# A change to a kernel

A Trainium2 kernel in raw Bass. Each change is traced through the code before it is run; then its result is given, and at the end why.

## The inputs

From the reference program:

~~~python
D_MODEL = 1024
BATCH = 1
SEQ = 256
DEPTH = 2
GRID_W = 64
CTX_LEN = 256
N_MIXERS = 3
N_MOD = 9
FFN_HIDDEN = 256 * ((8 * D_MODEL + 767) // 768)
FFN_RESIDUAL = 0.5
DN_HEAD_DIM = 128
DN_HEADS = D_MODEL // DN_HEAD_DIM
DN_CONV = 5
DN_CHUNK = 64
SWA_HEAD_DIM = 64
SWA_HEADS = D_MODEL // SWA_HEAD_DIM
SWA_KV_HEADS = SWA_HEADS // 4
WINDOW = 128
ATTN_BLOCK = 128
RET_HEADS = 4
RET_QK_DIM = D_MODEL // RET_HEADS
RET_V_DIM = 2 * RET_QK_DIM
RET_CHUNK = 128
ROPE_BASE = 10000.0
EPS = 1e-6
DEPTH_2 = 1
MEM_LEN = 256
NEG_INF = -1e30
CONV_DIM = D_MODEL
CONV_KERNEL = 31
SSD_INNER = 2 * D_MODEL
SSD_HEAD_DIM = 64
SSD_HEADS = SSD_INNER // SSD_HEAD_DIM
SSD_GROUPS = 4
SSD_STATE = 128
SSD_CONV = 4
SSD_CHUNK = 128
SSD_XBC = SSD_INNER + 2 * SSD_GROUPS * SSD_STATE
ATTN_HEADS = 16
ATTN_KV_HEADS = 4
ATTN_HEAD_DIM = 64
ATTN_DIM = ATTN_HEADS * ATTN_HEAD_DIM
ATTN_KV_DIM = ATTN_KV_HEADS * ATTN_HEAD_DIM
ATTN_WINDOW = 128
REL_BUCKETS = 32
REL_MAX_DIST = 128
XATTN_HEADS = 4
def setup_inputs(seed=0):
    out = dict(first_inputs(seed))
    for name, value in second_inputs(seed + 1).items():
        if name != "x":
            out[name + "_2"] = value
    return out
def setup_inputs(seed=0):
    import zlib
    import numpy as np
    out = dict(_drawn_inputs(seed))
    spreads = {}
    factors = {'norm_g': 5.744,
     'dn_o_gain': 8.0,
     'swa_q_gain': 8.0,
     'swa_k_gain': 8.0,
     'swa_sink': 8.0,
     'rel_table_2': 28.777,
     'norm_mix_2': 4.604,
     'gate_bias_2': 31.88,
     'conv_dw_b_2': 31.827,
     'conv_ln_g_2': 39.525,
     'conv_ln_b_2': 184.73,
     'ssd_conv_b_2': 32.759,
     'ssd_D_2': 200.0,
     'ssd_norm_g_2': 30.564,
     'attn_q_norm_2': 8.0,
     'attn_k_norm_2': 8.0,
     'attn_sinks_2': 200.0,
     'norm_xattn_2': 8.0,
     'norm_mem_2': 8.0,
     'xattn_q_norm_2': 8.0,
     'xattn_k_norm_2': 8.0,
     'norm_mlp_2': 14.176}
    for name, (base, spread) in spreads.items():
        noise = np.random.default_rng([zlib.crc32(name.encode()), seed]).standard_normal(out[name].shape)
        drawn = base * np.exp(spread * noise) if base else spread * noise
        out[name] = __import__('jax').numpy.asarray(drawn.astype(out[name].dtype))
    for name, factor in factors.items():
        out[name] = (out[name] * factor).astype(out[name].dtype)
    return out
~~~

## The kernel

This version passes the check below. Parts that the changes do not touch are left out, as marked.

~~~python
from contextlib import ExitStack
import concourse.bass as bass
from concourse import mybir
F32 = mybir.dt.float32
F32R = mybir.dt.float32r
ACT = mybir.ActivationFunctionType
ALU = mybir.AluOpType
AX_X = mybir.AxisListType.X
P = 128
D = 1024
KT = D // P
CTX, LAT = 256, 256
TOK = CTX + LAT
# ... lines 14 to 21 left out
CHUNKS = TOK // P
BLK, SMALL = 32, 5
# ... lines 24 to 30 left out
    def mark(self, *names):
        self.count += 1
        for name in names:
            assert self.steps.setdefault(name, self.count) == self.count, f"two steps are called {name}"
        return self.sem, 1
    def after(self, *name):
        if name not in self.steps:
            assert not self.counted, f"nothing makes {name}"
            return self.sem, 1
        return self.sem, self.steps[name]
# ... lines 41 to 75 left out
        self.PE, self.AC, self.DV, self.PO = (
            Progress(sem(name), steps.setdefault(name, {}), counted)
            for name in ("pe_done", "act_done", "dve_done", "pool_done"))
# ... lines 79 to 88 left out
        self.B = [ctx.enter_context(nc.psum_tensor(f"bank{b}", [P, BANK], F32)) for b in range(4)]
        self.upper = ctx.enter_context(nc.psum_tensor("upper_banks", [P, 4 * BANK], F32))
        self.B += [self.upper[:, b * BANK:(b + 1) * BANK] for b in range(4)]
        self.C = {}
# ... lines 93 to 101 left out
        self.mod, self.scale, self.gate = f("mod", 288), f("scale", 2, 3, 16), f("gate", 2, 3, 16)
        self.rms, self.rr = f("rms", 96), f("rr", 96)
# ... lines 104 to 112 left out
        at = self.at
# ... lines 114 to 119 left out
        self.sil, self.sq = f("silus", 120, 2, TOK), f("squares", 120, 2, TOK)
# ... lines 121 to 140 left out
        self.vnew, self.vnd, self.S = ([f(f"dn_{n}{d}", 120 + m + .5 * d, P) for d in range(2)] for m, n in enumerate(("vnew", "vnd", "state")))
        self.osq, self.ostat = f("dn_osq", 124, TOK), f("dn_ostat", 123, 32)
        self.rope, self.window = f("rope", 124, 2, LAT), f("window", 126, 2, TOK)
# ... lines 144 to 146 left out
        self.rt1, self.cols1 = f("swa_turned", 88, 2, TOK), f("swa_cols", 115, 2, 8, 4)
# ... lines 148 to 162 left out
        self.cme, self.st = f("ssd_cme", 10, 3, 2, P), f("ssd_st", 15, 2, P)
# ... lines 164 to 167 left out
        self.xsq = f("cross_squares", 116, 2, LAT)
        self.mem, self.mem_hi, self.mem_lo = f("mem", 64, KT, LAT), r("mem_hi", 72, KT, LAT), r("mem_lo", 48, KT, LAT)
        self.xk, self.xv, self.xq = f("cross_k", 88, KT, LAT), f("cross_v", 96, 2, D), f("cross_q", 24, KT, LAT)
        self.xo_hi, self.xo_lo = r("cross_o_hi", 32, KT, LAT), r("cross_o_lo", 40, KT, LAT)
        self.xsc, self.xpt, self.xcols = f("cross_scores", 108, 4, 256), f("cross_pt", 112, 2, 256), f("cross_cols", 114, 4, 8)
        self.mh_hi, self.mh_lo = r("hidden2_hi", 24, 4 * KT, LAT), r("hidden2_lo", 56, 4 * KT, LAT)
        self.relu, self.square = f("relus", 88, 4, LAT), f("relu_squares", 92, 4, LAT)
# ... lines 175 to 198 left out
    u, at = k.F.base[stream] + tile // per, tile % per * width
# ... lines 200 to 202 left out
def linear(k, pe, st, stream, n_tiles, depth, x, tokens, freed, ready=None, first=1, beside=None, banks=4):
# ... lines 204 to 207 left out
        mm = three(nc, k.B[n % banks][:, 0:tokens], w, x(d), d == 0, d == depth - 1)
# ... lines 209 to 236 left out
def linear_halves(k, pe, st, stream, n_tiles, depth, x, freed, norm, beside=None):
# ... lines 238 to 241 left out
        mm = three(nc, k.B[n][:, half_tokens(c)], w, [a[:, half_tokens(c)] for a in x(d)], d == 0 and c == 0, d == depth - 1)
# ... lines 243 to 297 left out
        src = k.sqs if n is None else k.sq[:, n % 2]
        for at in (2 * c, 2 * c + 1):
# ... lines 300 to 306 left out
    for at in (2 * c, 2 * c + 1):
        mm = k.nc.tensor.transpose(ck(k.B[5], at), k.rr[:, at:at + 1].to_broadcast([P, P]), k.C["ident"])
    mm.then_inc(*k.PE.mark((norm, "spread", c)))
def out_halves_pe(k, pe, st, stream, depth, x, freed, ready, norm, first=1):
    late = LATE[norm]
    linear(k, pe, st, stream, late[0], depth, x, TOK, freed, ready, first=first)
# ... lines 313 to 322 left out
    for at, (n, c, d) in enumerate(back):
# ... lines 324 to 333 left out
    mm = three(k.nc, late_bank(k, norm, n, c), w, [a[:, half_tokens(c)] for a in x(d)], d == 0 and n == LATE[norm][0], d == depth - 1)
# ... lines 335 to 341 left out
def late_act(k, act, norm, stream, parts):
    late, base = LATE[norm], k.F.base[stream]
    rms = lambda c: slice(2 * c, 2 * c + 2)
    def square(n, c):
        act.wait_ge(*k.DV.after(norm, "ev", n, c))
        if c == 0:
            act.wait_ge(*k.DV.after(norm, "sum", n - 2))
        k.nc.scalar.activation(k.sq[:, n % 2, half_tokens(c)], k.X[:, n, half_tokens(c)], ACT.Square).then_inc(*k.AC.mark((norm, "sq", n, c)))
# ... lines 350 to 353 left out
    def high(d, c):
        act.wait_ge(*k.DV.after(norm, "scaled", d, c))
        k.nc.scalar.activation(k.n_hi[:, d, half_tokens(c)], scaled_at(k, d), ACT.Identity,
                               bias=parts[c][3](d)).then_inc(*k.AC.mark((norm, "hi", d, c)))
# ... lines 358 to 380 left out
def late_dve(k, dve, st, norm, gate, parts):
# ... lines 382 to 387 left out
    def inverse(c):
        dve.wait_ge(*k.AC.after(norm, "rms", c))
        r = slice(2 * c, 2 * c + 2)
        nc.vector.reciprocal(k.rr[:, r], k.rms[:, r]).then_inc(*k.DV.mark((norm, "r", c)))
# ... lines 392 to 437 left out
        mm = nc.tensor.matmul(k.B[7][:, 8 * m:8 * m + 8], k.pieces[:, m * P:(m + 1) * P], k.C["sel"], start=True, stop=True)
# ... lines 439 to 451 left out
    at = slice(4 * u - 12, 4 * u + 4)
# ... lines 453 to 480 left out
    first = a if p == 0 else min(rows_until(st, p - 2) + ROW_LANDS - 1 if p >= 2 else a + ROW_LANDS - 1, b)
# ... lines 482 to 508 left out
def stat_pe(k, pe, st, d, tokens, bank=4):
    pe.wait_ge(*k.AC.after(st, "sq", d))
    for c in range(tokens // P):
        mm = k.nc.tensor.matmul(ck(k.B[bank], c), k.sq[:, d % 2, c * P:(c + 1) * P], k.C["ones"],
                                start=d == 0 and c == 0, stop=d == KT - 1, skip_group_check=True)
    mm.then_inc(*k.PE.mark((st, "stat", d)))
def busy_pe(k, n, bank=6):
    for _ in range(n):
        k.nc.tensor.matmul(k.B[bank][:, 0:256], k.C["ident"], k.C["cond_pack"][:, 0:256], start=True, stop=True)
def sums_pe(k, pe, st, tokens):
    for last, src in ((0, k.sqs), (1, k.sq[:, (KT - 1) % 2])):
# ... lines 520 to 523 left out
        if not last and st not in QUIET:
            busy_pe(k, 1)
    mm.then_inc(*k.PE.mark((st, "stat", KT - 1)))
def sums_act(k, act, st, d, src, ready):
# ... lines 528 to 531 left out
    to = k.sq[:, d % 2, 0:tokens] if d else k.sqs[:, 0:tokens]
# ... lines 533 to 539 left out
def rms_act(k, act, st, tokens, bank=4):
# ... lines 541 to 545 left out
def spread_pe(k, pe, st, tokens, bank=5):
    if st not in QUIET:
# ... lines 548 to 550 left out
        mm = k.nc.tensor.transpose(k.B[bank][:, c * P:(c + 1) * P], k.rr[:, c:c + 1].to_broadcast([P, P]), k.C["ident"])
    mm.then_inc(*k.PE.mark((st, "spread")))
    if st not in QUIET:
        busy_pe(k, BUSY[tokens])
BUSY = {TOK: 7, LAT: 4}
def norm_act(k, act, st, work, hi, parts):
    for d in range(KT):
        for n, (a, b, scale, shift) in enumerate(parts):
            act.wait_ge(*k.DV.after(st, "scaled", d, n))
            k.nc.scalar.activation(hi(d)[:, a:b], work(d)[:, a:b], ACT.Identity,
                                   bias=shift(d) if shift else 0.0).then_inc(*k.AC.mark((st, "hi", d, n)))
# ... lines 562 to 565 left out
def norm_scaled_dve(k, dve, st, d, src, work, parts, bank=5):
    if d == 0:
        dve.wait_ge(*k.PE.after(st, "spread"))
    for n, (a, b, scale, shift) in enumerate(parts):
# ... lines 570 to 572 left out
    for n, (a, b, scale, shift) in enumerate(parts):
# ... lines 574 to 581 left out
        if d and st in MODULATED:
# ... lines 583 to 587 left out
    if st in MODULATED:
# ... lines 589 to 593 left out
def modulated(k, l, n, first=0):
# ... lines 595 to 633 left out
        if st in ROWS:
# ... lines 635 to 645 left out
def out_pe(k, pe, st, stream, depth, x, tokens, freed, ready, stat=None, first=1, beside=None, late=False):
    def after(n):
        if beside is not None:
            beside(n)
    linear(k, pe, st, stream, KT, depth, x, tokens, freed, ready, first=first, beside=after)
    if stat and not late:
        sums_pe(k, pe, stat, tokens)
def out_act(k, act, st, stream, depth, tokens, stat=None, first=1):
# ... lines 654 to 657 left out
def out_dve(k, dve, st, tokens, gate=None, stat=None):
    nc = k.nc
    first = TOK - tokens
# ... lines 661 to 667 left out
            nc.vector.tensor_tensor(x, x, k.B[n % 4][:, 0:tokens], ALU.add).then_inc(*k.DV.mark((st, "ev", n)))
# ... lines 669 to 674 left out
    if stat in LATE:
# ... lines 676 to 686 left out
    nc, st = k.nc, "dn"
# ... lines 688 to 704 left out
                mm = nc.tensor.transpose(k.B[5][:, c * 32:(c + 1) * 32], k.abt[0:32, c * P:(c + 1) * P], k.C["ident"][0:32, 0:32])
# ... lines 706 to 724 left out
    nc, st = k.nc, "dn"
    B, dg, tmp = k.B, k.dg, k.ab_tmp
# ... lines 727 to 783 left out
    nc, st = k.nc, "dn"
    B, dg, tmp, C = k.B, k.dg, k.ab_tmp, k.C
# ... lines 786 to 823 left out
        mm = k.nc.tensor.matmul(ck(bank, c), lhs[:, c, :], rhs[:, c, :], start=True, stop=True)
# ... lines 825 to 834 left out
        for rows, to in which:
# ... lines 836 to 840 left out
        mm = k.nc.tensor.matmul(bank[to, c * 64:c * 64 + 64], lhs(c), rhs(c), start=True, stop=True)
# ... lines 842 to 844 left out
        mm = k.nc.tensor.transpose(ck(bank, c), src(c), k.C["ident"])
# ... lines 846 to 862 left out
    for bank, rhs, name, d in ((k.B[6], kh, "kk", 0), (k.B[7], qh, "kq", 1)):
# ... lines 864 to 908 left out
        mm = nc.tensor.matmul(ck(k.B[2 + d], c), k.Y[d][:, c, :], k.vtok[i % 2][:, c, :], start=c == 0, stop=True,
                              skip_group_check=True)
# ... lines 911 to 983 left out
def heads_pool(k, pool):
    nc = k.nc
    ident = k.level[:, 2 * SMALL, :].unsqueeze(1).to_broadcast([P, CHUNKS, BLK])
# ... lines 987 to 1027 left out
def heads_act(k, act):
# ... lines 1029 to 1045 left out
    def ys(i, d):
# ... lines 1047 to 1050 left out
        for c in range(CHUNKS):
            nc.scalar.activation(k.ps[d][:, c, :], k.Y[d][:, c, :], ACT.Identity,
                                 scale=column(dg["eg_neg"], (d * 4 + c) * 8 + i)).then_inc(*k.AC.mark(*([("head", i, "ys", d)] if c == 3 else [])))
# ... lines 1054 to 1072 left out
    for i in range(DN_HEADS + 1):
        levels, after = i < DN_HEADS, i + 1 < DN_HEADS
        for s in range(1, LAST + 1):
# ... lines 1076 to 1093 left out
            if t is not None and t < CHUNKS - 1:
                for d in range(2):
# ... lines 1096 to 1101 left out
                    nc.scalar.activation(k.vnd[d][:], k.vnew[d][:], ACT.Identity,
                                         scale=column(dg["ekd"], (d * 4 + c) * 8 + i - 1)).then_inc(*k.AC.mark(("head", i - 1, "vnd", t, d)))
# ... lines 1104 to 1259 left out
HEAD = 64
# ... lines 1261 to 1269 left out
def small_stat_pe(k, pe, st, name, n, chunks, sel, bank, at):
    if name == "q":
        pe.wait_ge(*(k.AC.after(st, "q rms", n - 1) if n else k.AC.after(st, "k rms", 1)))
    pe.wait_ge(*k.AC.after(st, name + " sq", n))
    for c in range(chunks):
        mm = k.nc.tensor.matmul(k.B[bank][:, at + 2 * c:at + 2 * c + 2], k.sq[:, n % 2, c * P:(c + 1) * P], sel,
                                start=True, stop=True)
    mm.then_inc(*k.PE.mark((st, name + " stat", n)))
def small_spread_pe(k, pe, st, name, n, chunks, bank, col, to):
# ... lines 1279 to 1283 left out
    mm.then_inc(*k.PE.mark((st, name + " spread", n)))
def window_project_pe(k, pe, w, norm, before):
    nc, st, x = k.nc, w.st, w.x
    kt, qt = w.n_tokens // P, LAT // P
    sel = k.C["sel64"]
    def key_norm(n):
        small_stat_pe(k, pe, st, "k", n, kt, sel, 4, 8 * n)
    def key_spread(n):
        if n:
            pe.wait_ge(*k.DV.after(st, "k normed", n - 1))
# ... lines 1294 to 1329 left out
    def turn(n):
        pe.wait_ge(*k.DV.after(st, "k normed", n))
        if n:
# ... lines 1333 to 1343 stand in the diff
        if w.rope and 1 <= n < 3:
            if n == 1:
# ... lines 1346 to 1356 stand in the diff
    def q_spread(n):
        if n == 0:
            pe.wait_ge(*k.DV.after(st, "k normed", 1))
        if n:
            pe.wait_ge(*k.DV.after(st, "q normed", n - 1))
# ... lines 1362 to 1374 stand in the diff
    def square(name, n, tile):
        tokens = tile.shape[-1]
        if name == "k" or n >= 2:
            if name == "q" or n >= 2:
# ... lines 1379 to 1385 stand in the diff
        scale, eps = (1.0 / HEAD, "eps") if name == "k" else (1.0, "eps_width")
        nc.scalar.activation(k.rms[:, at:at + width], k.B[4][:, at:at + width], ACT.Sqrt, scale=scale,
                             bias=k.C[eps]).then_inc(*k.AC.mark((st, name + " rms", n)))
    feed_act(k, act, k.F.ahead(w.streams[0], 2 * KT))
    for n in range(2):
        act.wait_ge(*k.PE.after(st + " k", "acc", n))
        nc.scalar.activation(w.keys[:, n, :], k.B[n][:, 0:w.n_tokens], ACT.Copy).then_inc(*k.AC.mark((st, "k", n)))
        square("k", n, w.keys[:, n, :])
# ... lines 1394 to 1396 left out
    for c in range(kt):
        act.wait_ge(*k.PE.after(st, "v"))
        nc.scalar.activation(w.v[:, c, :], k.B[w.vbank + c // 2][:, c % 2 * 256:c % 2 * 256 + 256], ACT.Copy).then_inc(*k.AC.mark((st, "v", c)))
# ... lines 1400 to 1407 stand in the diff
            band_act(k, act)
    root("q", KT - 1, 16 + 4 * (KT - 1), 2 * qt)
def window_project_dve(k, dve, w, fill=lambda n: None):
    nc, st, C = k.nc, w.st, k.C
    kt, qt = w.n_tokens // P, LAT // P
    def inverse(name, n, at, width):
        dve.wait_ge(*k.AC.after(st, name + " rms", n))
        nc.vector.reciprocal(k.rr[:, at:at + width], k.rms[:, at:at + width]).then_inc(*k.DV.mark((st, name + " r", n)))
# ... lines 1416 to 1429 stand in the diff
        dve.wait_ge(k.rope_landed, 32)
    for n in range(KT + 3):
# ... lines 1432 to 1445 stand in the diff
    return a, b, (b - a) // P
def half(t, hh):
    return t[hh * HEAD:(hh + 1) * HEAD]
def blk(b):
    return slice(b * P, (b + 1) * P)
def window_heads_pe(k, pe, w):
    nc, st = k.nc, w.st
    q_done = "q roped" if w.rope else "q normed"
    def scores(n, b):
# ... lines 1455 to 1459 left out
        for hh in range(2):
            x = 2 * b + hh
            if n:
                pe.wait_ge(*k.DV.after(st, "max", n - 1, x))
            nc.tensor.matmul(k.B[x][:, 0:e - a], half(w.q, hh)[:, n, blk(b)], half(w.keys, hh)[:, n // 4, a:e], start=True,
                             stop=True).then_inc(*k.PE.mark((st, "score", n, x)))
    def turned(n, x):
# ... lines 1467 to 1470 left out
        for t in range(kt):
            mm = nc.tensor.transpose(k.B[4 + x % 2][:, blk(t)], w.sc[:, n % 2, x, blk(t)], k.C["ident"])
        mm.then_inc(*k.PE.mark((st, "pT", n, x)))
# ... lines 1474 to 1479 stand in the diff
            pe.wait_ge(*k.DV.after("conv", CONV_APART))
        for hh in range(2):
            pe.wait_ge(*k.AC.after(st, "pt", n, 2 * b + hh))
        for t in range(kt):
            for hh in range(2):
                at = (2 * (n // 4) + hh) * HEAD
                mm = nc.tensor.matmul(half(k.B[6 + n % 2], hh)[:, blk(b)], w.v[:, a // P + t, at:at + HEAD], w.pt[:, 2 * b + hh, blk(t)],
# ... lines 1487 to 1493 stand in the diff
        turned(n, 1)
        scores(n + 1, 1)
# ... lines 1496 to 1500 left out
def window_heads_act(k, act, w):
    nc, st = k.nc, w.st
    nm, sums, es, tot, rt, sk = ([w.cols[:, p, m, :] for p in range(2)] for m in range(6))
    def exp(n, x):
# ... lines 1505 to 1508 left out
        s = w.sc[:, n % 2, x, 0:b - a]
        nc.scalar.activation(s, s, ACT.Exp, scale=-1.0, bias=nm[n % 2][:, x:x + 1],
                             accum_out=sums[n % 2][:, x:x + 1]).then_inc(*k.AC.mark((st, "exp", n, x)))
    def sink(n):
# ... lines 1513 to 1515 left out
        nc.scalar.activation(es[n % 2], sk[n % 2], ACT.Exp).then_inc(*k.AC.mark((st, "es", n)))
    def copy_p(n, x):
# ... lines 1518 to 1523 left out
        nc.scalar.activation(w.pt[:, x, 0:b - a], k.B[4 + x % 2][:, 0:b - a], ACT.Copy).then_inc(*k.AC.mark((st, "pt", n, x)))
    def out_high(n):
# ... lines 1526 to 1528 left out
        nc.scalar.activation(w.o_hi[:, n, :], k.B[6 + n % 2][:, 0:LAT], ACT.Copy).then_inc(*k.AC.mark((st, "o hi", n)))
# ... lines 1530 to 1543 left out
def window_heads_dve(k, dve, w, mask):
    nc, st = k.nc, w.st
    nm, sums, es, tot, rt, sk = ([w.cols[:, p, m, :] for p in range(2)] for m in range(6))
    def maximum(n, x):
        if n >= KT:
            return
        hh, b = COMBOS[x]
        a, e, kt = keys_of(w, x)
# ... lines 1552 to 1558 stand in the diff
        a, e, kt = keys_of(w, x)
        s = w.sc[:, n % 2, x, 0:e - a]
        nc.vector.tensor_scalar(s, s, rt[n % 2][:, x:x + 1], None, ALU.mult).then_inc(*k.DV.mark((st, "p", n, x)))
# ... lines 1562 to 1564 left out
        dve.wait_ge(*k.AC.after(st, "o hi", n))
        nc.vector.tensor_tensor(w.o_lo[:, n, :], k.B[6 + n % 2][:, 0:LAT], w.o_hi[:, n, :].bitcast(F32), ALU.subtract).then_inc(*k.DV.mark((st, "o lo", n)))
# ... lines 1567 to 1572 stand in the diff
        maximum(n, 3)
        dve.wait_ge(*k.DV.after(st, "max", n, 3))
        nc.vector.tensor_tensor(sk[p].rearrange("p (b h) -> p b h", b=2), nm[p].rearrange("p (b h) -> p b h", b=2),
                                w.sink[:, 2 * n:2 * n + 2].unsqueeze(1).to_broadcast([P, 2, 2]), ALU.subtract).then_inc(*k.DV.mark((st, "sk", n)))
# ... lines 1577 to 1579 left out
        nc.vector.tensor_tensor(tot[p], sums[p], es[p], ALU.add).then_inc(*k.DV.mark((st, "tot", n)))
        dve.wait_ge(*k.DV.after(st, "tot", n))
        nc.vector.reciprocal(rt[p], tot[p]).then_inc(*k.DV.mark((st, "rt", n)))
# ... lines 1583 to 1606 left out
def long_conv(k, dve):
    nc, w = k.nc, k.C["conv_dw_w"]
    for at in range(KT):
# ... lines 1610 to 1614 left out
        nc.vector.tensor_scalar(y, x, w[:, at, CONV - 1:CONV], k.C["conv_dw_b"][:, at:at + 1], ALU.mult,
                                ALU.add).then_inc(*k.DV.mark(("conv", at, CONV - 1)))
        yield
        for j in reversed(range(CONV - 1)):
            a = CONV - 1 - j
            dve.wait_ge(*k.DV.after("conv", at, j + 1))
            nc.vector.scalar_tensor_tensor(y[:, a:LAT], x[:, 0:LAT - a], w[:, at, j:j + 1], y[:, a:LAT], ALU.mult,
                                           ALU.add).then_inc(*k.DV.mark(("conv", at, j)))
# ... lines 1623 to 1648 left out
def gates_act(k, act):
    for n in range(24):
        feed_act(k, act, k.F.ahead("w_gate", (n + 1) * KT))
        act.wait_ge(*k.PE.after("gates", "acc", n))
        k.nc.scalar.activation(k.gates[:, n, :], k.B[n % 4][:, 0:LAT], ACT.Sigmoid,
                               bias=k.C["gate_bias"][:, n:n + 1]).then_inc(*k.AC.mark(("gates", "ev", n)))
# ... lines 1655 to 1689 left out
def beside_dve(k, dve, j):
    bank = k.B[2][:, 0:LAT]
# ... lines 1692 to 1742 left out
def xbc_act(k, act):
# ... lines 1744 to 1747 left out
    for n in range(24):
# ... lines 1749 to 1766 left out
        if 13 <= n < 17:
            for d in (2 * n - 26, 2 * n - 25):
                act.wait_ge(*k.DV.after("ln", "normed", d))
                nc.scalar.activation(k.cv[:, d, :], k.cv[:, d, :], ACT.Silu, scale=k.C["conv_ln_g"][:, d:d + 1],
                                     bias=k.C["conv_ln_b"][:, d:d + 1]).then_inc(*k.AC.mark(("ln", "silu", d)))
# ... lines 1772 to 1897 left out
def ssd_heads_act(k, act):
    nc, sg = k.nc, k.sg
    def first(j):
# ... lines 1901 to 1905 left out
        for x, (hh, c) in enumerate(SSD_COMBOS):
            col = c * 32 + 2 * j + hh
            at = c * P + hh * 64
            nc.scalar.activation(k.xdt[:, j % 3, c, hh, :], k.B[3 + j % 2][:, at:at + 64], ACT.Identity,
                                 scale=sg["dt"][:, col:col + 1]).then_inc(*k.AC.mark(*([("ssd", "xdt", j)] if x == 3 else [])))
# ... lines 1911 to 1919 left out
    def square(j):
        act.wait_ge(*k.PO.after("ssd", "y2", j))
        if j >= 2:
            act.wait_ge(*k.PE.after("ssd", "stat", j - 2))
        nc.scalar.activation(k.sq[:, j % 2, 0:LAT], k.z2[:, j, :], ACT.Square).then_inc(*k.AC.mark(("ssd", "sq", j)))
# ... lines 1925 to 2077 left out
def mix_pe(k, pe):
    out_pe(k, pe, "mix", "w_mix", KT, both2(k), LAT, lambda n: k.DV.after("mix", "ev", n - 4) if n >= 4 else k.AC.after("cross k", "ev", 4 + n),
           lambda d: k.PO.after("merged", "lo", d), stat="norm xattn", first=4, late=True,
           beside=lambda n: cross_stat_pe(k, pe, "cross k", KT - 6 + n) if n in (4, 5) else None)
def cross_vq_pe(k, pe):
# ... lines 2083 to 2097 left out
            if names:
                mm.then_inc(*k.PE.mark(*names))
# ... lines 2100 to 2112 stand in the diff
    if st == "cross q" and n == 0:
        pe.wait_ge(*k.AC.after("cross k", "rms"))
    for c in range(2):
# ... lines 2116 to 2154 stand in the diff
        act.wait_ge(*k.PE.after("cross v", e))
        for c in range(2):
# ... lines 2157 to 2180 stand in the diff
            mm = nc.tensor.matmul(k.B[x % 4][:, 0:256], k.xq[:, 2 * h + e, blk(b)], k.xk[:, 2 * h + e, :], start=e == 0, stop=e == 1)
        mm.then_inc(*k.PE.mark(("cross", "score", x)))
    def turned(x):
# ... lines 2184 to 2186 left out
        for t in range(2):
            mm = nc.tensor.transpose(k.B[4 + x % 2][:, blk(t)], k.xsc[:, x % 4, blk(t)], k.C["ident"])
        mm.then_inc(*k.PE.mark(("cross", "pT", x)))
    def output(x):
        h, b = CROSS[x]
# ... lines 2192 to 2194 left out
        for e in range(2):
            for t in range(2):
# ... lines 2197 to 2204 stand in the diff
        if x:
            output(x - 1)
        if x + 4 < 8:
            score(x + 4)
def cross_heads_act(k, act):
    nc = k.nc
    mx, nm, sums, rt = (k.xcols[:, n, :] for n in range(4))
    for x in range(10):
        if x < 8:
# ... lines 2214 to 2220 stand in the diff
            act.wait_ge(*k.PE.after("cross", "pT", y))
            if y >= 2:
                act.wait_ge(*k.PE.after("cross", "o", y - 2))
            nc.scalar.activation(k.xpt[:, y % 2, :], k.B[4 + y % 2][:, 0:256], ACT.Copy).then_inc(*k.AC.mark(("cross", "pt", y)))
        if x >= 2:
            y = x - 2
            h, b = CROSS[y]
            act.wait_ge(*k.PE.after("cross", "o", y))
            nc.scalar.activation(k.xo_hi[:, 2 * h:2 * h + 2, blk(b)], k.B[6 + y % 2][:, 0:256].rearrange("p (e t) -> p e t", e=2),
                                 ACT.Copy).then_inc(*k.AC.mark(("cross", "o hi", y)))
def cross_heads_dve(k, dve):
# ... lines 2232 to 2241 stand in the diff
        nc.vector.tensor_tensor(k.xo_lo[:, 2 * h:2 * h + 2, blk(b)], k.B[6 + y % 2][:, 0:256].rearrange("p (e t) -> p e t", e=2),
                                k.xo_hi[:, 2 * h:2 * h + 2, blk(b)].bitcast(F32), ALU.subtract).then_inc(*k.DV.mark(("cross", "o lo", y)))
    for x in range(2):
        maximum(x)
    for x in range(10):
        if x < 8:
            dve.wait_ge(*k.AC.after("cross", "exp", x))
            nc.vector.reciprocal(rt[:, x:x + 1], sums[:, x:x + 1]).then_inc(*k.DV.mark(("cross", "rt", x)))
            dve.wait_ge(*k.DV.after("cross", "rt", x))
            nc.vector.tensor_scalar(k.xsc[:, x % 4, :], k.xsc[:, x % 4, :], rt[:, x:x + 1], None, ALU.mult).then_inc(*k.DV.mark(("cross", "p", x)))
# ... lines 2252 to 2255 left out
def mlp2_pe(k, pe):
    freed = lambda n: k.DV.after("up2", "square", n - 8) if n >= 8 else None
    linear(k, pe, "up2", "w_mlp_up", 4 * KT, KT, both2(k), LAT, freed, norm_ready(k, "norm mlp"), first=4, banks=8)
    out_pe(k, pe, "down2", "w_mlp_down", 4 * KT, lambda d: (k.mh_hi[:, d, :], k.mh_lo[:, d, :]), LAT,
           lambda n: k.DV.after("down2", "ev", n - 4) if n >= 4 else k.DV.after("up2", "square", 4 * KT - 8 + n),
           lambda d: k.DV.after("up2", "lo", max(d, 4 * KT - 5)) if d == 0 or d > 4 * KT - 5 else None)
def mlp2_act(k, act):
    nc = k.nc
    def high(n):
        act.wait_ge(*k.DV.after("up2", "square", n))
        nc.scalar.activation(k.mh_hi[:, n, :], k.square[:, n % 4, :], ACT.Copy).then_inc(*k.AC.mark(("up2", "hi", n)))
    for n in range(4 * KT):
        feed_act(k, act, k.F.ahead("w_mlp_up", max(n + 1, 4) * KT))
        act.wait_ge(*k.PE.after("up2", "acc", n))
        if n >= 4:
            act.wait_ge(*k.DV.after("up2", "square", n - 4))
# ... lines 2272 to 2276 left out
def mlp2_dve(k, dve):
    nc = k.nc
    def low(n):
        dve.wait_ge(*k.AC.after("up2", "hi", n))
        nc.vector.tensor_tensor(k.mh_lo[:, n, :], k.square[:, n % 4, :], k.mh_hi[:, n, :].bitcast(F32), ALU.subtract).then_inc(*k.DV.mark(("up2", "lo", n)))
    for n in range(4 * KT):
# ... lines 2283 to 2285 left out
        nc.vector.tensor_tensor(k.square[:, n % 4, :], k.relu[:, n % 4, :], k.B[n % 8][:, 0:LAT], ALU.mult).then_inc(*k.DV.mark(("up2", "square", n)))
# ... lines 2287 to 2353 left out
def start_dve(k, dve):
    src, work, hi, lo = first_norm(k, TOK)
# ... lines 2356 to 2406 left out
def norm_of_act(k, act, st, tokens, where, parts):
    src, work, hi, lo = where
# ... lines 2409 to 2447 left out
def norm_of_dve(k, dve, st, tokens, where, parts):
    src, work, hi, lo = where
    norm_dve(k, dve, st, src, work, hi, lo, tokens, parts)
def dve_program(k, dve):
# ... lines 2452 to 2479 left out
    xbc_dve(k, dve)
    ssd_heads_dve(k, dve)
# ... lines 2482 to 2489 stand in the diff
    mlp2_dve(k, dve)
def pool_program(k, pool):
    norm = lambda st, where: norm_pool(k, pool, st, *where[1:])
# ... lines 2493 to 2522 left out
def sp_program(k, sp, out):
# ... lines 2524 to 2531 left out
    def rope():
        sp.wait_ge(*k.DV.after("ada mod", ROWS["mlp10"][1] // KT - 1))
        sp.dma_start(k.rope[:], dram["late_rope"]).then_inc(k.rope_landed, 16)
        sp.dma_start(k.window[:], dram["late_window"]).then_inc(k.rope_landed, 16)
# ... lines 2536 to 2608 left out
def shape_constants(c, t):
# ... lines 2610 to 2620 left out
    c["ident"] = np.eye(P, dtype=f)
    c["ones"] = np.ones((P, P), f)
    c["eps"] = np.full((P, 1), EPS, f)
    c["sel"] = (np.arange(P)[:, None] // 32 * 2 + np.arange(P)[:, None] % 32 - np.where(np.arange(P)[:, None] % 32 < 2, 0, 99) == np.arange(8)[None, :]).astype(f)
    c["sel64"] = (np.arange(P)[:, None] // HEAD == np.arange(2)[None, :]).astype(f)
    c["until"] = np.stack([a.astype(f) for a in ahead], 1)
    c["behind"] = np.stack([np.where(a, f(0), f(-1e30)) for a in ahead], 1)
    c["eps_width"] = np.full((P, 1), EPS * HEAD, f)
    c["eps_xattn"] = np.full((P, 1), EPS * 256, f)
    t["late_level"] = np.tile(np.stack([a.astype(f) for a in level], 1), (P // BLK, 1, 1))
    rot = np.zeros((P, P), f)
    for m in range(P):
        rot[(m + 32, m) if m % HEAD < 32 else (m - 32, m)] = -1 if m % HEAD < 32 else 1
    c["rot"] = rot
    n = np.arange(LAT)
    inv = (f(10000.0) ** (-np.arange(16, dtype=f) / f(16))).astype(f)
# ... lines 2637 to 2643 stand in the diff
    bucket = np.where(dist < 16, np.maximum(dist, 0), np.minimum(large, 31))
    band = np.where((dist >= 0) & (dist < 128), f(0), f(-1e30))
# ... lines 2646 to 2721 left out
~~~

## The check

Each version is built for the chip and then run in the instruction-level simulator with its race detector on. The run must end, and the outputs must be finite and agree with the reference within bounds. A version can fail by a data race, a semaphore race, a deadlock, NaN or inf, wrong values, a read of memory that it has not written, or a refusal by the build. The simulator fills memory that was never written with NaN and refuses most reads of bytes that still belong to an earlier tile.

## Change 1, to the kernel above

~~~diff
--- before.py
+++ after.py
@@ -1333,11 +1333,6 @@
             pe.wait_ge(*k.DV.after(st, "k roped", n - 1))
         nc.tensor.matmul(k.B[7][:, 0:LAT], k.C["rot"], w.keys[:, n, w.first:w.first + LAT], start=True,
                          stop=True).then_inc(*k.PE.mark((st, "k rot", n)))
-    def q_turn(n):
-        pe.wait_ge(*k.DV.after(st, "q normed", n))
-        if n:
-            pe.wait_ge(*k.DV.after(st, "q roped", n - 1))
-        nc.tensor.matmul(k.B[6][:, 0:LAT], k.C["rot"], w.q[:, n, :], start=True, stop=True).then_inc(*k.PE.mark((st, "q rot", n)))
     def beside(n):
         if n < 2:
             key_spread(n)
@@ -1346,11 +1341,11 @@
                 pe.wait_ge(*k.AC.after(st, "v", kt - 1))
             turn(n - 1)
         if n >= 1:
-            small_stat_pe(k, pe, st, "q", n - 1, qt, sel, 4, 16 + 4 * (n - 1))
-        if n >= 2:
+            query_stat_pe(k, pe, w, n - 1)
+        if n >= 2 and not w.rope:
             q_spread(n - 2)
-        if w.rope and n >= 3:
-            q_turn(n - 3)
+        if n >= 1 and w.rope:
+            query_turn_pe(k, pe, w, n - 1)
         if w.rope and n == 5:
             pe.wait_ge(*k.DV.after(st, "k roped", 1))
             band_pe(k, pe)
@@ -1362,13 +1357,20 @@
         small_spread_pe(k, pe, st, "q", n, qt, 5, 16 + 4 * n, 0)
     linear(k, pe, st + " q", w.streams[2], KT, KT, lambda d: [t[:, d, w.first:w.first + LAT] for t in x], LAT,
            lambda n: k.AC.after(st + " q", "ev", n - 4) if n >= 4 else k.AC.after(st, "k", n) if n < 2 else before(n), beside=beside)
-    small_stat_pe(k, pe, st, "q", KT - 1, qt, sel, 4, 16 + 4 * (KT - 1))
-    for n in range(KT - 2, KT):
-        q_spread(n)
-        if w.rope:
-            q_turn(n - 1)
-    if w.rope:
-        q_turn(KT - 1)
+    if not w.rope:
+        query_stat_pe(k, pe, w, KT - 1)
+        for n in range(KT - 2, KT):
+            q_spread(n)
+def query_stat_pe(k, pe, w, n):
+    small_stat_pe(k, pe, w.st, "q", n, LAT // P, k.C["sel64"], 4, query_inverse(n))
+def query_turn_pe(k, pe, w, n):
+    st = w.st
+    pe.wait_ge(*k.AC.after(st + " q", "ev", n))
+    if n:
+        pe.wait_ge(*k.DV.after(st, "q roped", n - 1))
+    k.nc.tensor.matmul(k.B[6][:, 0:LAT], k.C["rot"], w.q[:, n, :], start=True, stop=True).then_inc(*k.PE.mark((st, "q rot", n)))
+def query_inverse(n, x=0):
+    return 16 + 4 * n + x
 def window_project_act(k, act, w):
     nc, st = k.nc, w.st
     kt, qt = w.n_tokens // P, LAT // P
@@ -1379,7 +1381,8 @@
                 act.wait_ge(*k.PE.after(st, name + " stat", n - 2))
         else:
             act.wait_ge(*k.PE.after(st, "k stat", n))
-        act.wait_ge(*k.AC.after(*((st, "k", n) if name == "k" else (st + " q", "ev", n))))
+        if name == "k" or not w.rope:
+            act.wait_ge(*k.AC.after(*((st, "k", n) if name == "k" else (st + " q", "ev", n))))
         nc.scalar.activation(k.sq[:, n % 2, 0:tokens], tile, ACT.Square).then_inc(*k.AC.mark((st, name + " sq", n)))
     def root(name, n, at, width):
         act.wait_ge(*k.PE.after(st, name + " stat", 1 if name == "k" else n))
@@ -1400,8 +1403,14 @@
     for n in range(KT):
         feed_act(k, act, k.F.ahead(w.streams[2], (n + 1) * KT))
         act.wait_ge(*k.PE.after(st + " q", "acc", n))
-        nc.scalar.activation(w.q[:, n, :], k.B[n % 4][:, 0:LAT], ACT.Copy).then_inc(*k.AC.mark((st + " q", "ev", n)))
-        square("q", n, w.q[:, n, :])
+        if w.rope:
+            square("q", n, k.B[n % 4][:, 0:LAT])
+            if n == 0:
+                act.wait_ge(*k.DV.after(st, "gain"))
+            nc.scalar.activation(w.q[:, n, :], k.B[n % 4][:, 0:LAT], ACT.Identity, scale=w.gains[:, 0:1]).then_inc(*k.AC.mark((st + " q", "ev", n)))
+        else:
+            nc.scalar.activation(w.q[:, n, :], k.B[n % 4][:, 0:LAT], ACT.Copy).then_inc(*k.AC.mark((st + " q", "ev", n)))
+            square("q", n, w.q[:, n, :])
         if n:
             root("q", n - 1, 16 + 4 * (n - 1), 2 * qt)
         if w.rope and n == 6:
@@ -1416,14 +1425,9 @@
     def scaled(name, n, tile, gain):
         dve.wait_ge(*k.PE.after(st, name + " spread", n))
         nc.vector.scalar_tensor_tensor(tile, tile, gain, k.B[5][:, 0:tile.shape[-1]], ALU.mult, ALU.mult).then_inc(*k.DV.mark((st, name + " normed", n)))
-    def roped(name, n, tile, bank):
-        dve.wait_ge(*k.PE.after(st, name + " rot", n))
-        t = k.rt1[:, n % 2, 0:LAT]
-        nc.vector.tensor_tensor(t, k.B[bank][:, 0:LAT], k.rope[:, 1, :], ALU.mult).then_inc(*k.DV.mark((st, name + " sin", n)))
-        nc.vector.tensor_tensor(tile, tile, k.rope[:, 0, :], ALU.mult).then_inc(*k.DV.mark((st, name + " cos", n)))
-        dve.wait_ge(*k.DV.after(st, name + " cos", n))
-        nc.vector.tensor_tensor(tile, tile, t, ALU.add).then_inc(*k.DV.mark((st, name + " roped", n)))
     nc.vector.tensor_scalar(w.sink, w.sink, -1.0, None, ALU.mult).then_inc(*k.DV.mark((st, "sink")))
+    if w.rope:
+        nc.vector.tensor_scalar(w.gains[:, 0:1], w.gains[:, 0:1], -1.0, None, ALU.mult).then_inc(*k.DV.mark((st, "gain")))
     for n in range(2):
         inverse("k", n, 8 * n, 2 * kt)
     if w.rope:
@@ -1432,14 +1436,28 @@
         if n < 2:
             scaled("k", n, w.keys[:, n, :], w.gains[:, 1:2])
         if w.rope and 1 <= n < 3:
-            roped("k", n - 1, w.keys[:, n - 1, w.first:w.first + LAT], 7)
-        if 1 <= n <= KT:
-            inverse("q", n - 1, 16 + 4 * (n - 1), 2 * qt)
-        if 2 <= n < KT + 2:
+            roped_dve(k, dve, st, "k", n - 1, w.keys[:, n - 1, w.first:w.first + LAT], 7)
+        if w.rope and 1 <= n < KT:
+            roped_dve(k, dve, st, "q", n - 1, w.q[:, n - 1, :], 6)
+        if 1 <= n <= (KT - 1 if w.rope else KT):
+            inverse("q", n - 1, query_inverse(n - 1), 2 * qt)
+        if 2 <= n < KT + 2 and not w.rope:
             scaled("q", n - 2, w.q[:, n - 2, :], w.gains[:, 0:1])
-        if w.rope and n >= 3:
-            roped("q", n - 3, w.q[:, n - 3, :], 6)
         fill(n)
+def roped_dve(k, dve, st, name, n, tile, bank):
+    nc = k.nc
+    dve.wait_ge(*k.PE.after(st, name + " rot", n))
+    t = k.rt1[:, n % 2, 0:LAT] if name == "q" else k.rt1[:, n % 2, LAT:2 * LAT]
+    nc.vector.tensor_tensor(t, k.B[bank][:, 0:LAT], k.rope[:, 1, :], ALU.mult).then_inc(*k.DV.mark((st, name + " sin", n)))
+    nc.vector.tensor_tensor(tile, tile, k.rope[:, 0, :], ALU.mult).then_inc(*k.DV.mark((st, name + " cos", n)))
+    dve.wait_ge(*k.DV.after(st, name + " cos", n))
+    nc.vector.tensor_tensor(tile, tile, t, ALU.add).then_inc(*k.DV.mark((st, name + " roped", n)))
+def last_query_dve(k, dve, w):
+    n, st = KT - 1, w.st
+    roped_dve(k, dve, st, "q", n, w.q[:, n, :], 6)
+    at = query_inverse(n)
+    dve.wait_ge(*k.AC.after(st, "q rms", n))
+    k.nc.vector.reciprocal(k.rr[:, at:at + 4], k.rms[:, at:at + 4]).then_inc(*k.DV.mark((st, "q r", n)))
 COMBOS = [(hh, b) for b in range(2) for hh in range(2)]
 def keys_of(w, x):
     a, b = w.blocks[COMBOS[x][1]]
@@ -1474,6 +1492,8 @@
     def outputs(n, b):
         a, e = w.blocks[b]
         kt = (e - a) // P
+        if n == 0 and b == 0 and w.rope:
+            pe.wait_ge(*k.DV.after(st, "q roped", KT - 1))
         if n >= 2 and b == 0:
             pe.wait_ge(*k.DV.after(st, "o lo", n - 2))
         if n == 1 and b == 0 and not w.rope:
@@ -1487,7 +1507,11 @@
                                       start=t == 0, stop=t == kt - 1)
         mm.then_inc(*k.PE.mark((st, "o", n, b)))
     scores(0, 0)
+    if w.rope:
+        query_stat_pe(k, pe, w, KT - 1)
     scores(0, 1)
+    if w.rope:
+        query_turn_pe(k, pe, w, KT - 1)
     scores(1, 0)
     for n in range(KT):
         turned(n, 0)
@@ -1552,7 +1576,12 @@
         dve.wait_ge(*k.PE.after(st, "score", n, x))
         if n >= 2:
             dve.wait_ge(*k.PE.after(st, "pT", n - 2, x))
-        nc.vector.tensor_tensor_reduce(w.sc[:, n % 2, x, 0:e - a], k.B[x][:, 0:e - a], mask(n, hh, b), -1.0,
+        scale = -1.0
+        if w.rope:
+            if x == 0:
+                dve.wait_ge(*k.DV.after(st, "q r", n))
+            scale = k.rr[:, query_inverse(n, x):query_inverse(n, x) + 1]
+        nc.vector.tensor_tensor_reduce(w.sc[:, n % 2, x, 0:e - a], k.B[x][:, 0:e - a], mask(n, hh, b), scale,
                                        w.sink[:, 2 * n + hh:2 * n + hh + 1], ALU.add, ALU.min,
                                        nm[n % 2][:, x:x + 1]).then_inc(*k.DV.mark((st, "max", n, x)))
     def share(n, x):
@@ -1567,6 +1596,8 @@
     dve.wait_ge(*k.DV.after(st, "sink"))
     maximum(0, 0)
     maximum(0, 1)
+    if w.rope:
+        last_query_dve(k, dve, w)
     for n in range(KT):
         p = n % 2
         maximum(n, 2)
@@ -2100,13 +2131,11 @@
     linear(k, pe, "cross q", "w_xq", KT, KT, both2(k), LAT,
            lambda n: k.AC.after("cross q", "ev", n - 4) if n >= 4 else k.AC.after("cross v", n // 2, n % 2), norm_ready(k, "norm xattn"),
            first=1, beside=lambda n: cross_beside_pe(k, pe, n))
-    cross_stat_pe(k, pe, "cross q", KT - 1)
-    cross_spread_pe(k, pe, "cross q")
 def cross_beside_pe(k, pe, n):
     if n:
         cross_stat_pe(k, pe, "cross q", n - 1)
     if n == 1:
-        cross_spread_pe(k, pe, "cross k")
+        cross_spread_pe(k, pe)
 def cross_stat_pe(k, pe, st, n):
     at = (0 if st == "cross k" else 8) + n // 2 * 2
     pe.wait_ge(*k.AC.after(st, "sq", n))
@@ -2116,39 +2145,41 @@
         mm = k.nc.tensor.matmul(k.B[7][:, at + c:at + c + 1], k.xsq[:, n % 2, blk(c)], k.C["ones"][:, 0:1],
                                 start=n == 0 and c == 0, stop=n % 2 == 1, skip_group_check=True)
     mm.then_inc(*k.PE.mark((st, "stat", n)))
-def cross_spread_pe(k, pe, st):
-    at = 0 if st == "cross k" else 8
-    pe.wait_ge(*k.DV.after(st, "r"))
-    if st == "cross q":
-        pe.wait_ge(*k.DV.after("cross k", "normed", KT - 1))
+def cross_spread_pe(k, pe):
+    pe.wait_ge(*k.DV.after("cross k", "r"))
     for h in range(4):
         for c in range(2):
             mm = k.nc.tensor.transpose(k.B[5 + h // 2][:, (h % 2) * 256 + c * P:(h % 2) * 256 + (c + 1) * P],
-                                       k.rr[:, 16 + at + 2 * h + c:17 + at + 2 * h + c].to_broadcast([P, P]), k.C["ident"])
-    mm.then_inc(*k.PE.mark((st, "spread")))
-def cross_evict_act(k, act, st, n, to):
-    act.wait_ge(*k.PE.after(st, "acc", n))
-    k.nc.scalar.activation(to[:, n, :], k.B[n % 4][:, 0:LAT], ACT.Copy).then_inc(*k.AC.mark((st, "ev", n)))
-    act.wait_ge(*k.AC.after(st, "ev", n))
+                                       k.rr[:, 16 + 2 * h + c:17 + 2 * h + c].to_broadcast([P, P]), k.C["ident"])
+    mm.then_inc(*k.PE.mark(("cross k", "spread")))
+def cross_square_act(k, act, st, n, src):
     if n >= 2 or st == "cross q":
         act.wait_ge(*k.PE.after(*((st, "stat", n - 2) if n >= 2 else ("cross k", "stat", KT - 2 + n))))
-    k.nc.scalar.activation(k.xsq[:, n % 2, :], to[:, n, :], ACT.Square).then_inc(*k.AC.mark((st, "sq", n)))
-def cross_root_act(k, act, st):
-    at = 0 if st == "cross k" else 8
-    act.wait_ge(*k.PE.after(st, "stat", KT - 1))
-    scale, eps = (1.0 / 256, "eps") if st == "cross k" else (1.0, "eps_xattn")
-    k.nc.scalar.activation(k.rms[:, 16 + at:24 + at], k.B[7][:, at:at + 8], ACT.Sqrt, scale=scale, bias=k.C[eps]).then_inc(*k.AC.mark((st, "rms")))
+    k.nc.scalar.activation(k.xsq[:, n % 2, :], src, ACT.Square).then_inc(*k.AC.mark((st, "sq", n)))
+def cross_root_act(k, act):
+    act.wait_ge(*k.PE.after("cross k", "stat", KT - 1))
+    k.nc.scalar.activation(k.rms[:, 16:24], k.B[7][:, 0:8], ACT.Sqrt, scale=1.0 / 256, bias=k.C["eps"]).then_inc(*k.AC.mark(("cross k", "rms")))
+def cross_q_root_act(k, act, h):
+    at = cross_inverse(h, 0)
+    act.wait_ge(*k.PE.after("cross q", "stat", 2 * h + 1))
+    k.nc.scalar.activation(k.rms[:, at:at + 2], k.B[7][:, at - 16:at - 14], ACT.Sqrt,
+                           bias=k.C["eps_xattn"]).then_inc(*k.AC.mark(("cross q", "rms", h)))
+def cross_inverse(h, b):
+    return 24 + 2 * h + b
 def cross_k_act(k, act):
     for n in range(KT):
         feed_act(k, act, k.F.ahead("w_xk", (n + 1) * KT) - (1 if n == KT - 1 else 0))
-        cross_evict_act(k, act, "cross k", n, k.xk)
+        act.wait_ge(*k.PE.after("cross k", "acc", n))
+        k.nc.scalar.activation(k.xk[:, n, :], k.B[n % 4][:, 0:LAT], ACT.Copy).then_inc(*k.AC.mark(("cross k", "ev", n)))
+        act.wait_ge(*k.AC.after("cross k", "ev", n))
+        cross_square_act(k, act, "cross k", n, k.xk[:, n, :])
 def cross_vq_act(k, act):
     nc = k.nc
     feed_act(k, act, k.F.base["w_xv"] + SLOTS + 1)
     rms_act(k, act, "norm xattn", LAT)
     feed_act(k, act, k.F.base["w_xv"] + SLOTS + 3)
     norm_act(k, act, "norm xattn", lambda d: k.work2[:, d, :], lambda d: k.m_hi[:, d, :], gains_of(k, "norm_xattn"))
-    cross_root_act(k, act, "cross k")
+    cross_root_act(k, act)
     feed_act(k, act, k.F.ahead("w_xv", KT * 4))
     for e in range(2):
         feed_act(k, act, k.F.base["w_xv"] + 4 * (e + 1) + SLOTS)
@@ -2157,24 +2188,31 @@
             nc.scalar.activation(k.xv[:, c, e * 512:(e + 1) * 512], k.B[2 * e + c][:], ACT.Copy).then_inc(*k.AC.mark(("cross v", e, c)))
     for n in range(KT):
         feed_act(k, act, k.F.ahead("w_xq", (n + 1) * KT))
-        cross_evict_act(k, act, "cross q", n, k.xq)
-    cross_root_act(k, act, "cross q")
-def cross_normed_dve(k, dve, st, tile, gain):
-    at = 0 if st == "cross k" else 8
-    dve.wait_ge(*k.AC.after(st, "rms"))
-    k.nc.vector.reciprocal(k.rr[:, 16 + at:24 + at], k.rms[:, 16 + at:24 + at]).then_inc(*k.DV.mark((st, "r")))
-    dve.wait_ge(*k.PE.after(st, "spread"))
+        act.wait_ge(*k.PE.after("cross q", "acc", n))
+        cross_square_act(k, act, "cross q", n, k.B[n % 4][:, 0:LAT])
+        nc.scalar.activation(k.xq[:, n, :], k.B[n % 4][:, 0:LAT], ACT.Identity,
+                             scale=k.C["xattn_gains"][:, n % 2:n % 2 + 1]).then_inc(*k.AC.mark(("cross q", "ev", n)))
+        if n % 2 and n > 1:
+            cross_q_root_act(k, act, n // 2 - 1)
+    cross_q_root_act(k, act, 3)
+def cross_normed_dve(k, dve):
+    dve.wait_ge(*k.AC.after("cross k", "rms"))
+    k.nc.vector.reciprocal(k.rr[:, 16:24], k.rms[:, 16:24]).then_inc(*k.DV.mark(("cross k", "r")))
+    dve.wait_ge(*k.PE.after("cross k", "spread"))
     for n in range(KT):
         h = n // 2
-        k.nc.vector.scalar_tensor_tensor(tile[:, n, :], tile[:, n, :], k.C["xattn_gains"][:, gain + n % 2:gain + n % 2 + 1],
+        k.nc.vector.scalar_tensor_tensor(k.xk[:, n, :], k.xk[:, n, :], k.C["xattn_gains"][:, 2 + n % 2:3 + n % 2],
                                          k.B[5 + h // 2][:, (h % 2) * 256:(h % 2) * 256 + 256], ALU.mult,
-                                         ALU.mult).then_inc(*k.DV.mark((st, "normed", n)))
+                                         ALU.mult).then_inc(*k.DV.mark(("cross k", "normed", n)))
 CROSS = [(h, b) for h in range(4) for b in range(2)]
 def cross_heads_pe(k, pe):
     nc = k.nc
     def score(x):
         h, b = CROSS[x]
-        pe.wait_ge(*k.DV.after("cross q", "normed", 2 * h + 1))
+        if b == 0:
+            pe.wait_ge(*k.DV.after("cross k", "normed", 2 * h + 1))
+        if x < 4:
+            pe.wait_ge(*k.AC.after("cross q", "ev", 4 + x))
         if x >= 4:
             pe.wait_ge(*k.AC.after("cross", "exp", x - 4))
         for e in range(2):
@@ -2197,8 +2235,11 @@
                 at = (2 * h + e) * P
                 mm = nc.tensor.matmul(k.B[6 + x % 2][:, blk(e)], k.xv[:, t, at:at + P], k.xpt[:, x % 2, blk(t)], start=t == 0, stop=t == 1)
         mm.then_inc(*k.PE.mark(("cross", "o", x)))
-    for x in range(4):
-        score(x)
+    score(0)
+    score(1)
+    cross_stat_pe(k, pe, "cross q", KT - 1)
+    score(2)
+    score(3)
     for x in range(9):
         if x < 8:
             turned(x)
@@ -2214,7 +2255,8 @@
             act.wait_ge(*k.DV.after("cross", "nm", x))
             if x >= 4:
                 act.wait_ge(*k.PE.after("cross", "pT", x - 4))
-            nc.scalar.activation(k.xsc[:, x % 4, :], k.B[x % 4][:, 0:256], ACT.Exp, bias=nm[:, x:x + 1],
+            nc.scalar.activation(k.xsc[:, x % 4, :], k.B[x % 4][:, 0:256], ACT.Exp,
+                                 scale=k.rr[:, cross_inverse(*CROSS[x]):cross_inverse(*CROSS[x]) + 1], bias=nm[:, x:x + 1],
                                  accum_out=sums[:, x:x + 1]).then_inc(*k.AC.mark(("cross", "exp", x)))
         if 1 <= x < 9:
             y = x - 1
@@ -2232,10 +2274,16 @@
     nc = k.nc
     mx, nm, sums, rt = (k.xcols[:, n, :] for n in range(4))
     def maximum(x):
+        if x == 0:
+            for h in range(4):
+                at = cross_inverse(h, 0)
+                dve.wait_ge(*k.AC.after("cross q", "rms", h))
+                nc.vector.reciprocal(k.rr[:, at:at + 2], k.rms[:, at:at + 2]).then_inc(*k.DV.mark(("cross q", "r", h)))
         dve.wait_ge(*k.PE.after("cross", "score", x))
         nc.vector.reduce_max(mx[:, x:x + 1], k.B[x % 4][:, 0:256], AX_X).then_inc(*k.DV.mark(("cross", "max", x)))
         dve.wait_ge(*k.DV.after("cross", "max", x))
-        nc.vector.tensor_scalar(nm[:, x:x + 1], mx[:, x:x + 1], -1.0, None, ALU.mult).then_inc(*k.DV.mark(("cross", "nm", x)))
+        at = cross_inverse(*CROSS[x])
+        nc.vector.tensor_scalar(nm[:, x:x + 1], mx[:, x:x + 1], k.rr[:, at:at + 1], -1.0, ALU.mult, ALU.mult).then_inc(*k.DV.mark(("cross", "nm", x)))
     def outs(y):
         h, b = CROSS[y]
         dve.wait_ge(*k.AC.after("cross", "o hi", y))
@@ -2482,8 +2530,7 @@
     ssd_out_dve(k, dve)
     out_dve(k, dve, "mix", LAT, stat="norm xattn")
     norm_of_dve(k, dve, "norm xattn", LAT, second_norm(k), gains_of(k, "norm_xattn"))
-    cross_normed_dve(k, dve, "cross k", k.xk, 2)
-    cross_normed_dve(k, dve, "cross q", k.xq, 0)
+    cross_normed_dve(k, dve)
     cross_heads_dve(k, dve)
     out_dve(k, dve, "cross out", LAT, stat="norm mlp")
     norm_of_dve(k, dve, "norm mlp", LAT, second_norm(k), gains_of(k, "norm_mlp"))
@@ -2637,7 +2684,7 @@
     ang = np.concatenate([(n // 64).astype(f)[:, None] * inv, (n % 64).astype(f)[:, None] * inv], 1)
     t["late_rope"] = np.stack([np.tile(fn(ang).astype(f).T, (4, 1)) for fn in (np.cos, np.sin)], 1)
     q, key = np.arange(P)[:, None], np.arange(LAT)[None, :]
-    window = [np.where(np.abs(q + P * b - key) <= 128, f(0), f(-1e30)) for b in range(2)]
+    window = [np.where(np.abs(q + P * b - key) <= 128, f(0), f(1e30)) for b in range(2)]
     t["late_window"] = np.stack([np.concatenate([np.zeros((P, CTX), f), m], 1) for m in window], 1)
     dist = 255 - np.arange(384)
     large = 16 + (np.log(np.maximum(dist, 1).astype(f) / f(16)) / f(np.log(128 / 16)) * f(16)).astype(np.int32)
~~~

### Trace

1. Hunks, in order.
- 1333: `q_turn` removed (B[6], waits "q normed", "q roped").
- 1346: `beside` calls `query_stat_pe` (B[4] columns 16+4n) and, for rope, `query_turn_pe(n - 1)`; rope loses `q_spread`.
- 1362: the rope tail is removed; new helpers.
- 1379, 1400: rope `square` reads B[n % 4]; eviction scaled by `w.gains[:, 0:1]`.
- 1416, 1432: gain negated; `roped_dve` with separate rt1 halves; `last_query_dve`.
- 1474, 1487: `outputs(0, 0)` waits "q roped" 7; stat 7 and turn 7 move among the scores.
- 1552, 1567: the scale of `maximum` becomes an rr column; `last_query_dve` called.
- 2100 to 2157: cross q spread and normed removed; per-head root on B[7]; xq scaled at eviction.
- 2157 to 2232: new `score` waits; stat 7 moved; Exp scale and nm use rr 24..31.
- 2482: one `cross_normed_dve`. 2637: mask becomes +1e30.

2. Window arithmetic. Old: sc = -(s + mask), nm = min seeded by the negated sink. New: q carries -gain, so the bank holds -s', the mask is +1e30, and the scale is a positive reciprocal: sc = -s + large on masked keys. Rotation is linear, so scaling afterwards is equal. Stat column `at + 2 * c` plus hh matches x = 2b + hh in COMBOS, so `query_inverse(n, x)` picks the right column. Whether `k.window` also feeds the non-rope mask is in lines left out. Whether `tensor_tensor_reduce` takes a pointer scale the Trainium skill does not say.

3. Moved stat 7 on B[4], columns 44..47. It waits "q rms" 6 and "q sq" 7. The root reads them, DVE waits "q rms" 7 in `last_query_dve`, and that stands before `maximum(0, 2)`. `turned(0, 0)` writes B[4]; its waits (lines 1467 to 1470) are left out. The `rt` it needs through `share` comes after `maximum(n, 3)`, hence after that DVE wait.

4. B[6] in the window. `query_turn_pe(n)` waits "q roped" n-1, which follows the "q sin" read of B[6]; `outputs(0, 0)` waits "q roped" 7. `band_pe` at n = 5 now sits between turn 4 and turn 5; its banks are left out. rt1: at DVE trip n = 1, k 0 uses `[:, 0, 256:512]` and q 0 uses `[:, 0, 0:256]`, disjoint. The deadlock question: PE stat 7 needs ACT sq 7 and rms 6, both earlier on ACT; turn 7 needs "q roped" 6 from DVE trip 7, before `maximum(0, 0)`. No cycle among printed lines. Window scores overwrite B[0..3]; "q ev" 6 is awaited by turn 6 in `beside(7)`, covering B[0], B[1], B[2]; `scores(0, 1)` writes B[2] and B[3] after stat 7, which waits only "q sq" 7, while "q ev" 7 reads B[3] after the square. `query_turn_pe(7)` waits ev 7 only after `scores(0, 1)`. The waits at the head of `scores` (1455 to 1459) are left out; a possible race, undecided.

5. Cross q, ACT trips. n = 0: square (waits cross k stat 6), ev 0. n = 3: wait acc 3, square 3 waits `(st, "stat", 1)`, ev 3, then root h = 0 waits stat 1 and reads `k.B[7][:, 8:10]`. n = 5: root 1, waits stat 3, columns 10:12. n = 7: square 7 waits stat 5, ev 7, root 2 waits stat 5, columns 12:14. Then root 3 waits stat 7, columns 14:16.

6. Cross q, PE trips. `cross_beside_pe` issues stat n-1 at n. `at = 8 + n // 2 * 2`: stats 0, 1 write columns 8, 9; stats 2, 3 columns 10, 11; stats 4, 5 columns 12, 13; stats 6, 7 columns 14, 15, all in B[7]. Each waits `k.AC.after(st, "sq", n)`; n = 0 also waits "cross k" "rms". Lines 2109 to 2116 are printed in full, so these are all its waits. Only n = 0, c = 0 has `start`, and later groups overwrite on clear bits in disjoint columns, which the Trainium skill, PSUM — Partial Sum Buffer, lists as a working idiom.

7. Is root 0 ordered against the stats in the same bank? ACT order: sq 2, ev 2, sq 3, ev 3, root 0, sq 4. Root 0 waits only stat 1. Stat 2 needs sq 2, and stat 3 needs sq 3; both increments precede root 0. The wait on acc 3 may cover stat 2 depending on where `linear` calls `beside` (left out), but stat 3 needs sq 3, which itself follows acc 3, so acc 3 cannot cover it. Root 0 never waits stat 3, and stat 3 never waits "cross q" "rms" 0. Stat 4 waits sq 4, whose count includes rms 0, so the exposure is stat 3. TensorE writes B[7] columns 10, 11 on all 128 partitions while ScalarE may read columns 8, 9 of that bank. The Trainium skill, PSUM — Partial Sum Buffer, states that two engines on one bank and quadrant collide even at disjoint columns. The old root read B[7] once, after stat 7; the window path guards the same pattern with the wait on "q rms" n-1 in `small_stat_pe`. No such line exists here.

8. The pattern repeats. Root 1 (after sq 5, waits stat 3) is unordered with stat 5, columns 12, 13. Root 2 (after sq 7, waits stat 5) is unordered with stat 7, now issued after `score(1)`, and with stat 6 unless acc 7 covers it. Root 3 follows stat 7 by its wait.

9. Cross scores. `score(x)`, x < 4, waits ev 4+x before overwriting B[x]; that also covers xq[2h], xq[2h+1] for h = 0, 1. For x = 4 (h = 2, xq 4, 5) and x = 6 (xq 6, 7), `score(3)` already waited ev 7. xk is covered by "cross k" "normed" 2h+1. `turned(1)` writes B[5], which normed 0..3 read; `score(2)` waits normed 3. `output(0)` writes B[6], read by normed 4..7; it follows pt 0, hence p 0 on DVE, later in the count. `output(1)` writes B[7] after pt 1, later on ACT than root 3.

10. Cross DVE. `maximum(0)` waits rms 0..3; rms 3 needs stat 7, issued after `score(1)`, which needs only normed 1 and ev 5: no cycle. The nm op reads `k.rr[:, 24]` after waiting "max" 0, whose count exceeds the four reciprocals, so the same-engine read is closed. Exp waits nm x, covering its scale column. Values: exp(r·s − r·max) with r positive, x = 2h + b mapping to column 24 + 2h + b as the stats lay it out.

11. Weighing. The missing order between root 0 and stat 3 on B[7] is structural and shown by printed lines; it exists on every schedule, whether or not the two overlap in time. The window B[3] race is only possible and would be of the same kind, and earlier. The pointer scale could meet a refusal, but nothing printed shows it. The forecast is a PSUM bank conflict on B[7], reported as a data race.

Verdict before the run: it fails with a data race (chance of passing: 30 in 100).

### Result

The version failed with a data race.

~~~text
PsumBankConflict: PSUM bank conflict (core 0): Activation READ(upper_banks) and the earlier PE WRITE(upper_banks) both use PSUM bank 7, partitions 0-31, and nothing orders them: the earlier instruction is PE instruction #16261 and engine Activation is only synchronized with PE instructions through #16259.
Prior Instruction I-26681 :  PE Matmult out=[dt.float32@upper_banks_set+1547:[[2048, 128], [1, 1]]] in=[dt.float32@k_cond_pack_set+537:[[665, 128], [1, 1]], dt.float32@cross_squares_190_set+128:[[512, 128], [1, 128]]] start_tensor_calc=False stop_tensor_calc=False tile_size=(128, 128) tile_position=(0, 0)  update:S[pe_done]++1
Current Instruction I-5931 : ACT Activation wait:S[pe_done]>=1368 out=[dt.float32@rms_set+24:[[96, 128], [1, 2]]] in=[dt.float32@upper_banks_set+1544:[[2048, 128], [1, 2]], dt.float32@k_pack_set+910:[[1541, 128], [1, 1]], 1, 0] func=ActivationFunctionType.Sqrt  update:S[act_done]++1
~~~

## Trying a fix

Step 7 found this, naming stat 3. The `cross_squares` offset 128 and column 11 (1547 less 1536) show stat 2; ACT's synchronization ends at #16259. Root 0 reads columns 8, 9. Stats 2, 4, 6 must wait for roots 0, 1, 2; PE order covers the odd stats (step 8).

~~~diff
--- before.py
+++ after.py
@@ -2140,6 +2140,6 @@
     at = (0 if st == "cross k" else 8) + n // 2 * 2
     pe.wait_ge(*k.AC.after(st, "sq", n))
-    if st == "cross q" and n == 0:
-        pe.wait_ge(*k.AC.after("cross k", "rms"))
+    if st == "cross q" and n % 2 == 0:
+        pe.wait_ge(*(k.AC.after("cross q", "rms", n // 2 - 1) if n else k.AC.after("cross k", "rms")))
     for c in range(2):
         mm = k.nc.tensor.matmul(k.B[7][:, at + c:at + c + 1], k.xsq[:, n % 2, blk(c)], k.C["ones"][:, 0:1],
~~~

Each even stat now follows the root that reads the previous pair, so no PE write to B[7] is left unordered with a root. The new risk is a deadlock: stat 2 waits root 0, which needs acc 3, square 3 and stat 1. The message puts stat 2 after acc 3 likely, so no cycle appears; stats 4 and 6 repeat the pattern. Values after the window remain unproved, a smaller risk. Chance of passing: 84 in 100.

The patched version passed the check.

The pass confirms that waits by the even stats on the roots order B[7], without a cycle; the patched version was not run on a chip. The message settles the "likely": ACT waits acc 3 before root 0 and is synchronized with PE only through #16259, so the stat 2 matmul #16261 comes after acc 3. That stats 4 and 6 repeat the pattern rested on left-out lines of `linear`. The patch cures the fault. It gives up the overlap of stats 2, 4 and 6 with the square and eviction of ACT's current trip.

## Why change 1 failed

The rule is that of the message and of step 7: accesses by two engines to one bank and quadrant need an order between them, even at disjoint columns. Before the change a single root read the cross q columns of B[7], after stat `KT - 1`, so no later cross q stat could meet it.

On a chip (not run) an overlap would raise `PSUM_COLLISION` and could corrupt the read; timing decides whether it happens.

The trace in hindsight. Step 7 decided it: root 0 on B[7] unordered against cross q stat matmuls. Step 7 is false in one place: "so the exposure is stat 3". Stats 2 and 3 are both exposed, and step 11 repeats the stat 3 pairing. The result settles step 7's doubt: the wait on acc 3 does not cover stat 2, so stat 6 in step 8 is likely exposed too, and so is stat 4 against root 1, which step 8 leaves out. Step 4 is false where it says that stat 7 "waits only" the square and so suspects a race on B[3], which step 11 repeats. `small_stat_pe` also waits "q rms" 6, as step 3 says, and ACT runs that root after "q ev" 7 in trip 7, so the printed lines already order `scores(0, 1)` after the read of B[3]. The pointer scale in step 2 builds and matches the reference in the simulator. Step 3, on `turned(0, 0)`, and step 9, on `output`, rested on left-out waits.

To carry over. When one read of a PSUM statistics bank is split into per-head reads between the matmuls that still fill that bank, check each read against every matmul into the same bank and quadrants, not only the one that wrote its columns. Each such matmul needs an order in one direction, by a wait or through one before it on its engine, placed so that it forms no cycle.
